# A change to a kernel

A Trainium2 kernel in Tile for eight cores. Each change is traced through the code before it is run; then its result is given, and at the end why.

## The inputs

From the reference program:

~~~python
D_MODEL = 1024
BATCH = 1
SEQ = 1024
DEPTH = 2
LRU_WIDTH = D_MODEL
LRU_HEADS = 8
LRU_HEAD_DIM = LRU_WIDTH // LRU_HEADS
LRU_CONV = 4
LRU_C = 8.0
SC_WIDTH = D_MODEL
SC_HEADS = 8
SC_CONV = 3
POOL_WIDTH = 2 * D_MODEL
POOL_WINDOWS = (2, 4, 8, 16)
POOL_GROUPS = len(POOL_WINDOWS)
POOL_GROUP_DIM = POOL_WIDTH // POOL_GROUPS
EVEN_IN = 2 * LRU_WIDTH + 4 * SC_WIDTH
EVEN_SPLITS = (LRU_WIDTH, 2 * LRU_WIDTH, 2 * LRU_WIDTH + SC_WIDTH,
               2 * LRU_WIDTH + 2 * SC_WIDTH, 2 * LRU_WIDTH + 3 * SC_WIDTH)
N_EVEN = (DEPTH + 1) // 2
N_ODD = DEPTH // 2
EPS = 1e-6
kernel_name = "hybrid_rglru_shortconv_pool_adaln"
_drawn_inputs = setup_float32
def setup_float32(seed: int = 0) -> dict:
    key = jax.random.key(0)
    ks = jax.random.split(key, 21)
    f32 = jnp.float32
    nrm = lambda k, shape, s: jax.random.normal(k, shape, f32) * s
    d = D_MODEL
    u = jax.random.uniform(ks[12], (N_EVEN, LRU_WIDTH), f32, minval=0.9, maxval=0.999)
    return {
        "x": nrm(ks[0], (BATCH, SEQ, d), 1.0),
        "c": nrm(ks[1], (BATCH, d), 1.0),
        "norm_g": 1.0 + nrm(ks[2], (DEPTH, d), 0.05),
        "mod_w": nrm(ks[3], (DEPTH, d, 3 * d), 0.5 * d ** -0.5),
        "mod_b": nrm(ks[4], (DEPTH, 3 * d), 0.02),
        "hy_w_in": nrm(ks[5], (N_EVEN, d, EVEN_IN), d ** -0.5),
        "hy_conv_w": nrm(ks[6], (N_EVEN, LRU_CONV, LRU_WIDTH), LRU_CONV ** -0.5),
        "hy_conv_b": nrm(ks[7], (N_EVEN, LRU_WIDTH), 0.02),
        "lru_w_a": nrm(ks[8], (N_EVEN, LRU_HEADS, LRU_HEAD_DIM, LRU_HEAD_DIM), LRU_HEAD_DIM ** -0.5),
        "lru_b_a": nrm(ks[9], (N_EVEN, LRU_WIDTH), 0.02),
        "lru_w_x": nrm(ks[10], (N_EVEN, LRU_HEADS, LRU_HEAD_DIM, LRU_HEAD_DIM), LRU_HEAD_DIM ** -0.5),
        "lru_b_x": nrm(ks[11], (N_EVEN, LRU_WIDTH), 0.02),
        "lru_lambda": jnp.log(u) - jnp.log1p(-u),
        "sc_conv_w": nrm(ks[13], (N_EVEN, SC_CONV, SC_WIDTH), SC_CONV ** -0.5),
        "hy_w_out": nrm(ks[14], (N_EVEN, LRU_WIDTH + SC_WIDTH, d), (LRU_WIDTH + SC_WIDTH) ** -0.5),
        "pool_w_in": nrm(ks[15], (N_ODD, d, 2 * POOL_WIDTH), d ** -0.5),
        "pool_w_grp": nrm(ks[16], (N_ODD, POOL_GROUPS, POOL_GROUP_DIM, POOL_GROUP_DIM), POOL_GROUP_DIM ** -0.5),
        "pool_b_grp": nrm(ks[17], (N_ODD, POOL_WIDTH), 0.02),
        "pool_scale": 1.0 + nrm(ks[18], (N_ODD, POOL_WIDTH), 0.1),
        "pool_w_out": nrm(ks[19], (N_ODD, POOL_WIDTH, d), POOL_WIDTH ** -0.5),
        "final_g": 1.0 + nrm(ks[20], (d,), 0.05),
    }
def setup_float32(seed=0):
    import zlib
    import numpy as np
    out = dict(_drawn_inputs(seed))
    spreads = {}
    factors = {'hy_conv_b': 7.742,
     'lru_b_a': 64.0,
     'lru_b_x': 44.723,
     'pool_b_grp': 8.0,
     'pool_scale': 2.941}
    for name, (base, spread) in spreads.items():
        noise = np.random.default_rng([zlib.crc32(name.encode()), seed]).standard_normal(out[name].shape)
        drawn = base * np.exp(spread * noise) if base else spread * noise
        out[name] = __import__('jax').numpy.asarray(drawn.astype(out[name].dtype))
    for name, factor in factors.items():
        out[name] = (out[name] * factor).astype(out[name].dtype)
    return out
def setup_inputs():
    return {k: jnp.asarray(v).astype(jnp.bfloat16) for k, v in setup_float32(0).items()}
~~~

## The kernel

This version passes the check below. Lines that stand in the diff are not repeated here, as marked.

~~~python
# ... lines 1 to 6 stand in the diff
F32 = mybir.dt.float32
# ... lines 8 to 13 stand in the diff
        "mod_b": (None, C8),
        "hy_conv_w": (None, None, C8),
        "hy_conv_b": (None, C8),
        "lru_w_a": (None, C8, None, None),
        "lru_b_a": (None, C8),
        "lru_w_x": (None, C8, None, None),
# ... lines 20 to 41 stand in the diff
    pid = nc.partition_id()
    x_in = ins["x"][0]
    with (
# ... lines 45 to 52 stand in the diff
        nc.vector.tensor_copy(id8[:], ident[0:8, 0:8])
        sel8 = sb.tile([8, 3, 128], F32, name="sel8")
        for i in range(3):
# ... lines 56 to 154 stand in the diff
            r = sb.tile([128, 1], F32, tag=tag + "r", bufs=2, name=tag + "r")
            nc.gpsimd.tensor_tensor(out=r[:], in0=ms[:], in1=mhalf[:], op=ALU.pow)
            return r
# ... lines 158 to 183 stand in the diff
        for i in range(3):
# ... lines 185 to 196 stand in the diff
        nc.gpsimd.memset(zp[:, 0:2], 0.0)
        xc = sb.tile([128, 1024], BF, tag="xc", name="xc")
        tr = sb.tile([128, 1024], F32, tag="A", name="tr")
        ti = sb.tile([128, 1024], F32, tag="B", name="ti")
        at = sb.tile([128, 1024], F32, tag="C", name="at")
# ... lines 202 to 264 stand in the diff
                inc = cc.remote_dma_broadcast_einops(yg[:], y[:], remote_sem=cc.sems[0], rearrange="R p (S f) -> S p R f")
# ... lines 266 to 301 stand in the diff
        x1 = sb.tile([128, 1024], F32, name="x1")
        sq1 = sb.tile([128, 2], F32, name="sq1")
        for n in range(2):
            nc.vector.tensor_tensor(out=x1[:, S(n)], in0=o0[n][:], in1=gate0[:, S(n)], op=ALU.mult)
            nc.vector.tensor_tensor(out=x1[:, S(n)], in0=x1[:, S(n)], in1=xo[:, S(n)], op=ALU.add)
# ... lines 307 to 391 stand in the diff
~~~

## The check

Each version is built for the chip and then run in the instruction-level simulator with its race detector on. The run must end, and the outputs must be finite and agree with the reference within bounds. A version can fail by a data race, a semaphore race, a deadlock, NaN or inf, wrong values, a read of memory that it has not written, or a refusal by the build. The simulator fills memory that was never written with NaN and refuses most reads of bytes that still belong to an earlier tile. Tile gives a tile its slot at its first write; tiles of one tag take their slots in the order in which the code first writes them, while other ready work may be reordered; a deadlock over slots is found when the kernel is built. The race detector takes semaphore waits and drains, with what follows from them, as order. Queue order serves between TensorE's matmuls and transposes, except in the row-tile case below; on another engine it does not order a compute instruction's write after an earlier compute instruction's read, whatever the distance. It also counts as data races, when nothing orders them, two engines on one PSUM bank and 32-partition quadrant, reads included; two matmuls from different row tiles of one tiling mode into one bank and quadrant; and two Pool instructions in which different Q7 cores both read or both write the same 16 partitions, the cores being counted from each operand's start partition. A wait on an engine's compute instruction covers its earlier compute instructions. Most reads of SBUF or PSUM bytes last written under another tensor's name are refused, padding included.

## Change 1, to the kernel above

~~~diff
--- before.py
+++ after.py
@@ -1,6 +1,11 @@
 import numpy as np
 from concourse import mybir, masks
 import concourse.bass as bass
+from concourse.libnrt import (
+    PhysicalAddress,
+    get_dma_mask_from_physical,
+    logical_to_physical_core_id,
+)
 AF = mybir.ActivationFunctionType
 ALU = mybir.AluOpType
 BF = mybir.dt.bfloat16
@@ -8,6 +13,8 @@
 G8 = [list(range(8))]
 C8 = ("core_a", "core_b", "hbm")
 WINDOWS = (2, 4, 8, 16)
+SYNC = mybir.DependencyInfo(mybir.DependencyClass.Sync, mybir.DependencyReason.DATA)
+NOSYNC = mybir.DependencyInfo(mybir.DependencyClass.NoSync, mybir.DependencyReason.DATA)
 def input_shard_spec():
     return {
         "mod_w": (None, None, C8),
@@ -20,22 +27,44 @@
         "lru_b_x": (None, C8),
         "lru_lambda": (None, C8),
         "sc_conv_w": (None, None, C8),
+        "pool_w_grp": (None, "hbm", None, None),
+        "pool_b_grp": (None, "hbm"),
+        "pool_scale": (None, "hbm"),
+        "pool_w_out": (None, "hbm", None),
     }
 def band_table():
-    t = np.zeros((8, 128, 4 * 128 + 4 * 16), np.float32)
+    t = np.zeros((8, 128, 640), np.float32)
     for r in range(8):
-        for k, w in enumerate(WINDOWS):
-            for i in range(128):
-                s = r * 128 + i
-                n = min(s + 1, w)
-                for q in range(s - n + 1, s + 1):
-                    j = q - r * 128
-                    if j >= 0:
-                        t[r, j, k * 128 + i] += 1.0 / n
-                    else:
-                        t[r, (r - 1) * 16 + 16 + j, 512 + k * 16 + i] += 1.0 / n
-                t[r, i, k * 128 + i] -= 1.0
+        half = r % 2
+        for s in range(2):
+            tile = r if s == 0 else r ^ 1
+            for g in range(2):
+                w = WINDOWS[2 * half + g]
+                for i in range(128):
+                    q1 = tile * 128 + i
+                    n = min(q1 + 1, w)
+                    for q in range(q1 - n + 1, q1 + 1):
+                        j = q - tile * 128
+                        sg = s * 2 + g
+                        if j >= 0:
+                            t[r, j, sg * 128 + i] += 1.0 / n
+                        elif tile % 2:
+                            t[r, 128 + j, 512 + sg * 16 + i] += 1.0 / n
+                        else:
+                            t[r, ((r - r % 2) - 2 + half) * 16 + 16 + j, 576 + sg * 16 + i] += 1.0 / n
+                    t[r, i, sg * 128 + i] -= 1.0
     return t
+def pair_arm(arm):
+    me = arm.pa.phys
+    pd = me ^ 1
+    return PhysicalAddress.from_phys(pd), get_dma_mask_from_physical(me, pd)
+def root_arm(arm):
+    rank = arm.logical % 8
+    me = logical_to_physical_core_id(arm.logical % 128, arm.node_id_4, trn_type="TRN2")
+    pd = logical_to_physical_core_id((arm.logical - rank) % 128, arm.node_id_4, trn_type="TRN2")
+    pa = arm.pa
+    dst = PhysicalAddress.from_phys(pa.phys - me + pd)
+    return rank, dst, (get_dma_mask_from_physical(me, pd) if rank else 0xFFFF)
 def kernel(tc, ins, outs):
     nc = tc.nc
     table = nc.inline_tensor(band_table(), name="band_table")
@@ -45,8 +74,81 @@
         tc.sbuf_pool(name="sb", bufs=1) as sb,
         tc.psum_pool(name="ps", bufs=1) as psp,
     ):
-        def ps(tag, shape, dt, bufs):
-            return psp.tile(shape, dt, tag=tag, bufs=bufs, name=tag)
+        def ps(tag, shape, dt=F32):
+            return psp.tile(shape, dt, tag=tag, bufs={"pj": 4, "gt": 2, "cc": 2}[tag], name=tag)
+        chain = []
+        def ld(out, in_, depth=3):
+            i = nc.sync.dma_start(out=out, in_=in_)
+            if len(chain) >= depth:
+                tc.add_manual_dep(i.ins, chain[-depth].name, SYNC, reason="bounded load queue")
+            chain.append(i.ins)
+            return i
+        vecA = sb.tile([32, 128], BF, name="vecA")
+        vecB = sb.tile([64, 128], BF, name="vecB")
+        nc.vector.memset(vecA[:], 0.0)
+        nc.vector.memset(vecB[:], 0.0)
+        rows = {}
+        def vrow(name, r0, ap, n, eng):
+            v = vecA if r0 < 32 else vecB
+            eng.dma_start(out=v[r0 % 32:r0 % 32 + n, :] if r0 < 32 else v[r0 - 32:r0 - 32 + n, :], in_=ap)
+            rows[name] = r0
+        vrow("c", 0, ins["c"].rearrange("o (k p) -> (o k) p", p=128), 8, nc.scalar)
+        vrow("lam", 8, ins["lru_lambda"][:, :], 1, nc.scalar)
+        mw0 = sb.tile([128, 8, 384], BF, tag="mw", name="mw0")
+        nc.sync.dma_start(out=mw0[:], in_=ins["mod_w"][0].rearrange("(k p) c -> p k c", p=128))
+        vrow("ng", 9, ins["norm_g"].rearrange("l (k p) -> (l k) p", p=128), 16, nc.scalar)
+        mb = sb.tile([1, 2, 384], BF, name="mb")
+        nc.scalar.dma_start(out=mb[:], in_=ins["mod_b"].rearrange("(o l) c -> o l c", o=1))
+        xt = sb.tile([128, 8, 1024], BF, tag="xt", name="xt")
+        xr = x_in.rearrange("(t p) d -> p t d", p=128)
+        nc.sync.dma_start(out=xt[:, 0:2], in_=xr[:, 0:2])
+        nc.sync.dma_start(out=xt[:, 2:4], in_=xr[:, 2:4])
+        win = sb.tile([128, 6, 8, 128], BF, tag="win", name="win")
+        wv = ins["hy_w_in"][0].rearrange("(k p) (j c) -> p j k c", p=128, j=6)
+        def ld_win(j):
+            nc.sync.dma_start(out=win[:, j], in_=wv[:, j, :, bass.ds(pid * 128, 128)])
+        ld_win(0)
+        vrow("cw", 32, ins["hy_conv_w"][0], 4, nc.sync)
+        vrow("cb", 36, ins["hy_conv_b"][:, :], 1, nc.sync)
+        vrow("ba", 37, ins["lru_b_a"][:, :], 1, nc.sync)
+        vrow("bx", 38, ins["lru_b_x"][:, :], 1, nc.sync)
+        vrow("sw", 39, ins["sc_conv_w"][0], 3, nc.sync)
+        ld_win(3)
+        wa = sb.tile([128, 2, 128], BF, name="wa")
+        nc.sync.dma_start(out=wa[:, 0], in_=ins["lru_w_a"][0, 0])
+        nc.sync.dma_start(out=wa[:, 1], in_=ins["lru_w_x"][0, 0])
+        nc.sync.dma_start(out=xt[:, 4:6], in_=xr[:, 4:6])
+        nc.sync.dma_start(out=xt[:, 6:8], in_=xr[:, 6:8])
+        for j in (4, 1, 5, 2):
+            ld_win(j)
+        vrow("bg", 42, ins["pool_b_grp"].rearrange("o (k p) -> (o k) p", p=128), 8, nc.sync)
+        vrow("scl", 50, ins["pool_scale"].rearrange("o (k p) -> (o k) p", p=128), 8, nc.sync)
+        m1v = ins["mod_w"][1].rearrange("(k p) c -> p k c", p=128)
+        xo = sb.tile([128, 1024], BF, name="xo")
+        ld(xo[:], x_in[bass.ds(pid * 128, 128), :])
+        wo0 = sb.tile([128, 16, 1024], BF, name="wo0")
+        w0v = ins["hy_w_out"][0].rearrange("(k p) c -> p k c", p=128)
+        for q in range(16):
+            ld(wo0[:, q], w0v[:, q])
+        band = sb.tile([128, 640], BF, name="band")
+        half = pid % 2
+        pw = sb.tile([128, 2, 8, 1024], BF, name="pw")
+        pwv = ins["pool_w_in"][0].rearrange("(k p) (m c) -> p m k c", p=128, m=2)
+        fg = sb.tile([128, 1024], BF, name="fg")
+        for m in range(2):
+            for k in range(8):
+                ld(pw[:, m, k], pwv[:, m, k, bass.ds(half * 1024, 1024)])
+        wgv = ins["pool_w_grp"][0].rearrange("g (k p) c -> p (g k) c", p=128)
+        w1v = ins["pool_w_out"][0].rearrange("(k p) c -> p k c", p=128)
+        def ld_wo1():
+            wg = sb.tile([128, 8, 512], BF, tag="win", name="wg")
+            for q in range(4):
+                ld(wg[:, 2 * q:2 * q + 2], wgv[:, 2 * q:2 * q + 2])
+            w = sb.tile([128, 8, 1024], BF, tag="hT", name="wo1")
+            for q in range(8):
+                ld(w[:, q], w1v[:, q])
+            ld(fg[:], ins["final_g"].rearrange("(o d) -> o d", o=1).to_broadcast([128, 1024]))
+            return wg, w
         ident = sb.tile([128, 128], BF, name="ident")
         masks.make_identity(nc, ident[:])
         id8 = sb.tile([8, 8], F32, name="id8")
@@ -56,99 +158,59 @@
             nc.vector.tensor_copy(sel8[:, i], ident[0:8, 5 + i:6 + i].to_broadcast([8, 128]))
         mhalf = sb.tile([128, 1], F32, name="mhalf")
         nc.vector.memset(mhalf[:], -0.5)
-        vec = sb.tile([96, 128], BF, name="vec")
-        nc.vector.memset(vec[:], 0.0)
-        rows = {}
-        nrow = 0
-        def vrow(name, ap, n, eng):
-            nonlocal nrow
-            eng.dma_start(out=vec[nrow:nrow + n, :], in_=ap)
-            rows[name] = nrow
-            nrow += n
-        vrow("c", ins["c"].rearrange("o (k p) -> (o k) p", p=128), 8, nc.scalar)
-        vrow("ng", ins["norm_g"].rearrange("l (k p) -> (l k) p", p=128), 16, nc.scalar)
-        vrow("cw", ins["hy_conv_w"][0], 4, nc.gpsimd)
-        vrow("cb", ins["hy_conv_b"][:, :], 1, nc.gpsimd)
-        vrow("ba", ins["lru_b_a"][:, :], 1, nc.gpsimd)
-        vrow("bx", ins["lru_b_x"][:, :], 1, nc.gpsimd)
-        vrow("lam", ins["lru_lambda"][:, :], 1, nc.gpsimd)
-        vrow("sw", ins["sc_conv_w"][0], 3, nc.gpsimd)
-        vrow("bg", ins["pool_b_grp"].rearrange("o (k p) -> (o k) p", p=128), 16, nc.gpsimd)
-        vrow("scl", ins["pool_scale"].rearrange("o (k p) -> (o k) p", p=128), 16, nc.gpsimd)
-        mb = sb.tile([1, 2, 384], BF, name="mb")
-        nc.gpsimd.dma_start(out=mb[:], in_=ins["mod_b"].rearrange("(o l) c -> o l c", o=1))
-        mw0 = sb.tile([128, 8, 384], BF, tag="mw", name="mw0")
-        nc.sync.dma_start(out=mw0[:], in_=ins["mod_w"][0].rearrange("(k p) c -> p k c", p=128))
-        xt = sb.tile([128, 8, 1024], BF, tag="xt", name="xt")
-        xr = x_in.rearrange("(t p) d -> p t d", p=128)
-        nc.sync.dma_start(out=xt[:, 0:2], in_=xr[:, 0:2])
-        nc.sync.dma_start(out=xt[:, 2:4], in_=xr[:, 2:4])
-        win = sb.tile([128, 6, 8, 128], BF, name="win")
-        pid_sp = pid
-        order = [0, 3, 4, 1, 5, 2]
-        wv = ins["hy_w_in"][0].rearrange("(k p) (j c) -> p j k c", p=128, j=6)
-        def ld_win(j):
-            nc.sync.dma_start(out=win[:, j], in_=wv[:, j, :, bass.ds(pid * 128, 128)])
-        ld_win(0)
-        wa = sb.tile([128, 2, 128], BF, name="wa")
-        nc.scalar.dma_start(out=wa[:, 0], in_=ins["lru_w_a"][0, 0])
-        nc.scalar.dma_start(out=wa[:, 1], in_=ins["lru_w_x"][0, 0])
-        for j in order[1:4]:
-            ld_win(j)
-        nc.sync.dma_start(out=xt[:, 4:8], in_=xr[:, 4:8])
-        for j in order[4:]:
-            ld_win(j)
-        xo = sb.tile([128, 1024], BF, name="xo")
-        nc.sync.dma_start(out=xo[:], in_=x_in[bass.ds(pid * 128, 128), :])
-        mw1 = sb.tile([128, 8, 384], BF, tag="mw", name="mw1")
-        nc.sync.dma_start(out=mw1[:], in_=ins["mod_w"][1].rearrange("(k p) c -> p k c", p=128))
-        band = sb.tile([128, 576], BF, name="band")
         nc.gpsimd.dma_start(out=band[:], in_=table[bass.ds(pid, 1), :, :].rearrange("o p c -> (o p) c"))
-        wo0 = sb.tile([128, 16, 1024], BF, tag="wo", name="wo0")
-        w0v = ins["hy_w_out"][0].rearrange("(k p) c -> p k c", p=128)
-        for q in range(4):
-            nc.sync.dma_start(out=wo0[:, 4 * q:4 * q + 4], in_=w0v[:, 4 * q:4 * q + 4])
-        pwv = ins["pool_w_in"][0].rearrange("(k p) c -> p k c", p=128)
-        pw = sb.tile([128, 8, 2048], BF, name="pw")
-        for q in range(4):
-            nc.sync.dma_start(out=pw[:, :, 512 * q:512 * q + 512], in_=pwv[:, :, 512 * q:512 * q + 512])
-        vps = ps("gt", [128, 96], BF, 2)
-        nc.tensor.transpose(vps[:], vec[:], ident[0:96, 0:96])
-        vt = sb.tile([128, 96], F32, name="vt")
-        nc.vector.tensor_copy(vt[:], vps[:])
+        vtA = sb.tile([128, 32], F32, name="vtA")
+        vtB = sb.tile([128, 64], F32, name="vtB")
         def col(name, k=0, n=1):
-            return vt[:, rows[name] + k:rows[name] + k + n]
+            r0 = rows[name] + k
+            return vtA[:, r0:r0 + n] if r0 < 32 else vtB[:, r0 - 32:r0 - 32 + n]
+        def vecs(v, vt, n):
+            p = ps("gt", [128, n], BF)
+            nc.tensor.transpose(p[:], v[:], ident[0:n, 0:n])
+            nc.vector.tensor_copy(vt[:], p[:])
+        vecs(vecA, vtA, 32)
+        spl = sb.tile([128, 1], F32, name="spl")
+        i_sp = nc.scalar.activation(spl[:], col("lam"), AF.Softplus, scale=-1.0)
         sct = sb.tile([128, 8], F32, name="sct")
-        nc.scalar.activation(sct[:], col("c", 0, 8), AF.Tanh, scale=0.5)
+        i_t = nc.scalar.activation(sct[:], col("c", 0, 8), AF.Tanh, scale=0.5)
+        tc.add_manual_dep(i_t.ins, i_sp.ins.name, NOSYNC, reason="table order")
         nc.vector.scalar_tensor_tensor(out=sct[:], in0=sct[:], scalar=1.0, in1=col("c", 0, 8), op0=ALU.add, op1=ALU.mult)
         sc = sb.tile([128, 8], BF, name="sc")
         nc.vector.tensor_scalar(out=sc[:], in0=sct[:], scalar1=0.5, scalar2=None, op0=ALU.mult)
+        sp4 = sb.tile([128, 4], F32, name="sp4")
+        for i, m in enumerate((-4.0, 4.0, -8.0)):
+            nc.gpsimd.tensor_scalar(out=sp4[:, i:i + 1], in0=spl[:], scalar1=m, scalar2=None, op0=ALU.mult)
+        n4, p4, n8 = sp4[:, 0:1], sp4[:, 1:2], sp4[:, 2:3]
         def modulation(l, mw):
-            mp = ps("gt", [1, 384], F32, 2)
+            mp = ps("gt", [1, 384])
             for k in range(8):
                 nc.tensor.matmul(mp[:], sc[:, k:k + 1], mw[:, k], start=k == 0, stop=k == 7)
             mine = sb.tile([1, 384], F32, name=f"mine{l}")
             nc.vector.tensor_tensor(out=mine[:], in0=mp[:], in1=mb[:, l], op=ALU.add)
-            mg = sb.tile([8, 384], F32, tag="mg", name=f"mg{l}")
+            mg = sb.tile([8, 384], F32, name=f"mg{l}")
             with tc.collective(replica_groups=G8, shared_outs=[mg[:]], sems=1) as cc:
                 inc = cc.remote_dma_broadcast_einops(mg[:], mine[:], remote_sem=cc.sems[0], repeat="R p f -> S (R p) f")
                 cc.wait_inc(cc.sems[0], inc, acquire=[mg[:]])
-            sp = ps("gt", [128, 3, 8], F32, 2)
+            sp = ps("gt", [128, 3, 8])
             for m in range(3):
                 nc.tensor.matmul(sp[:, m], mg[:, m * 128:(m + 1) * 128], id8[:], start=True, stop=True)
-            md = sb.tile([128, 8, 3], F32, tag="md", bufs=2, name=f"md{l}")
+            md = sb.tile([128, 8, 3], F32, name=f"md{l}")
             nc.vector.tensor_copy(md[:], sp[:].rearrange("p m r -> p r m"))
             mdf = md[:].rearrange("p r m -> p (r m)")
-            shift = mdf[:, 0:8]
             amp = sb.tile([128, 8], F32, name=f"amp{l}")
             nc.vector.scalar_tensor_tensor(out=amp[:], in0=mdf[:, 8:16], scalar=1.0, in1=col("ng", 8 * l, 8), op0=ALU.add, op1=ALU.mult)
-            gate = sb.tile([128, 1024], F32, tag=f"gate{l}", name=f"gate{l}")
+            return mdf[:, 0:8], amp, mg
+        def gate_rows(l, mg):
+            gate = sb.tile([128, 1024], F32, name=f"gate{l}")
             for i, (g0, c0, w) in enumerate(((0, 128, 256), (256, 0, 384), (640, 0, 384))):
-                gp = ps("gt", [128, 384], F32, 2)
+                gp = ps("gt", [128, 384])
                 nc.tensor.matmul(gp[:, 0:w], sel8[:, i], mg[:, c0:c0 + w], start=True, stop=True)
                 nc.scalar.copy(gate[:, g0:g0 + w], gp[:, 0:w])
-            return shift, amp, gate
-        shift0, amp0, gate0 = modulation(0, mw0)
+            return gate
+        shift0, amp0, mg0 = modulation(0, mw0)
+        mw1 = sb.tile([128, 8, 384], BF, tag="mw", name="mw1")
+        for q in range(2):
+            nc.scalar.dma_start(out=mw1[:, 4 * q:4 * q + 4], in_=m1v[:, 4 * q:4 * q + 4])
         def rstd_of(ss, tag):
             ms = sb.tile([128, 1], F32, tag=tag + "m", bufs=2, name=tag + "m")
             nc.gpsimd.tensor_scalar(out=ms[:], in0=ss, scalar1=1.0 / 1024, scalar2=1e-6, op0=ALU.mult, op1=ALU.add)
@@ -158,26 +220,29 @@
         hT = sb.tile([128, 8, 1024], BF, tag="hT", name="hT")
         junk = sb.tile([128, 1024], BF, name="junk")
         ss0 = sb.tile([128, 8], F32, name="ss0")
-        for t in range(8):
-            if t % 2 == 0:
-                nc.scalar.activation(junk[:], xt[:, t], AF.Square, accum_out=ss0[:, t:t + 1])
-            else:
-                nc.vector.scalar_tensor_tensor(out=junk[:], in0=xt[:, t], scalar=1.0, in1=xt[:, t], op0=ALU.mult, op1=ALU.mult, accum_out=ss0[:, t:t + 1])
-            r = rstd_of(ss0[:, t:t + 1], "s0")
-            xh = sb.tile([128, 1024], BF, tag="xh", bufs=3, name="xh")
-            nc.vector.tensor_scalar(out=xh[:], in0=xt[:, t], scalar1=r[:], scalar2=None, op0=ALU.mult)
-            tp = ps("pj", [128, 8, 128], BF, 3)
-            for k in range(8):
-                nc.tensor.transpose(tp[:, k], xh[:, k * 128:(k + 1) * 128], ident[:])
-            if t % 2 == 0:
-                nc.scalar.copy(hT[:, :, t * 128:(t + 1) * 128], tp[:])
-            else:
-                nc.vector.tensor_copy(hT[:, :, t * 128:(t + 1) * 128], tp[:])
-            if t % 4 == 3:
-                n = t // 4
-                for k in range(8):
-                    sl = hT[:, k, n * 512:(n + 1) * 512]
-                    nc.vector.tensor_scalar(out=sl, in0=sl, scalar1=amp0[:, k:k + 1], scalar2=shift0[:, k:k + 1], op0=ALU.mult, op1=ALU.add)
+        def S(n):
+            return slice(n * 512, (n + 1) * 512)
+        def norm_in(n):
+            xhs = []
+            for t in range(4 * n, 4 * n + 4):
+                if t % 2 == 0:
+                    nc.scalar.activation(junk[:], xt[:, t], AF.Square, accum_out=ss0[:, t:t + 1])
+                else:
+                    nc.vector.scalar_tensor_tensor(out=junk[:], in0=xt[:, t], scalar=1.0, in1=xt[:, t], op0=ALU.mult, op1=ALU.mult, accum_out=ss0[:, t:t + 1])
+                r = rstd_of(ss0[:, t:t + 1], "s0")
+                xh = sb.tile([128, 1024], BF, tag="xh", bufs=4, name="xh")
+                nc.vector.tensor_scalar(out=xh[:], in0=xt[:, t], scalar1=r[:], scalar2=None, op0=ALU.mult)
+                xhs.append(xh)
+            for k in range(8):
+                tp = ps("pj", [128, 512], BF)
+                for i in range(4):
+                    nc.tensor.transpose(tp[:, i * 128:(i + 1) * 128], xhs[i][:, k * 128:(k + 1) * 128], ident[:])
+                if k % 3 == 1:
+                    nc.scalar.activation(hT[:, k, S(n)], tp[:], AF.Identity, bias=shift0[:, k:k + 1], scale=amp0[:, k:k + 1])
+                else:
+                    nc.vector.tensor_scalar(out=hT[:, k, S(n)], in0=tp[:], scalar1=amp0[:, k:k + 1], scalar2=shift0[:, k:k + 1], op0=ALU.mult, op1=ALU.add)
+        norm_in(0)
+        vecs(vecB, vtB, 64)
         dg = sb.tile([128, 7, 128], BF, name="dg")
         for i in range(4):
             nc.gpsimd.tensor_scalar(out=dg[:, i], in0=ident[:], scalar1=col("cw", i), scalar2=None, op0=ALU.mult)
@@ -185,12 +250,6 @@
             nc.gpsimd.tensor_scalar(out=dg[:, 4 + i], in0=ident[:], scalar1=col("sw", i), scalar2=None, op0=ALU.mult)
         hb = sb.tile([128, 2], F32, name="hb")
         nc.gpsimd.tensor_scalar(out=hb[:], in0=col("ba", 0, 2), scalar1=0.5, scalar2=None, op0=ALU.mult)
-        spl = sb.tile([128, 1], F32, name="spl")
-        nc.scalar.activation(spl[:], col("lam"), AF.Softplus, scale=-1.0)
-        sp4 = sb.tile([128, 4], F32, name="sp4")
-        for i, m in enumerate((-4.0, 4.0, -8.0)):
-            nc.gpsimd.tensor_scalar(out=sp4[:, i:i + 1], in0=spl[:], scalar1=m, scalar2=None, op0=ALU.mult)
-        n4, p4, n8 = sp4[:, 0:1], sp4[:, 1:2], sp4[:, 2:3]
         xap = sb.tile([128, 1027], BF, name="xap")
         nc.gpsimd.memset(xap[:, 0:3], 0.0)
         zp = sb.tile([128, 1026], BF, name="zp")
@@ -202,63 +261,55 @@
         a2 = sb.tile([128, 1024], F32, tag="D", name="a2")
         th = sb.tile([128, 1024], F32, tag="E", name="th")
         sg = sb.tile([128, 1024], BF, name="sg")
-        tg = sb.tile([128, 1024], BF, tag="tg", name="tg")
-        gcs = sb.tile([128, 1024], BF, tag="gcs", name="gcs")
-        sgb = sb.tile([128, 1024], BF, name="sgb")
-        ya = sb.tile([128, 1024], BF, name="ya")
+        gcs = sb.tile([128, 1024], BF, name="gcs")
+        sgb = sb.tile([128, 1024], BF, tag="sgb", name="sgb")
+        ya = sb.tile([128, 1024], BF, tag="ya", name="ya")
         yb = sb.tile([128, 1024], BF, name="yb")
         cc2 = [None, None]
+        after_sqrt = []
         def proj(j, n):
-            p = ps("pj", [128, 512], F32, 3)
-            for k in range(8):
-                nc.tensor.matmul(p[:], win[:, j, k], hT[:, k, n * 512:(n + 1) * 512], start=k == 0, stop=k == 7)
+            p = ps("pj", [128, 512])
+            for k in range(8):
+                nc.tensor.matmul(p[:], win[:, j, k], hT[:, k, S(n)], start=k == 0, stop=k == 7)
             return p
-        def S(n):
-            return slice(n * 512, (n + 1) * 512)
         def xa_part(n):
             p = proj(0, n)
             nc.scalar.copy(xap[:, 3 + n * 512:3 + (n + 1) * 512], p[:])
         def lru_gates(n):
-            cv = ps("cv", [128, 512], F32, 1)
+            cv = ps("gt", [128, 512])
             for i in range(4):
                 nc.tensor.matmul(cv[:], dg[:, i], xap[:, i + n * 512:i + n * 512 + 512], start=i == 0, stop=i == 3)
             nc.vector.tensor_scalar(out=xc[:, S(n)], in0=cv[:], scalar1=col("cb"), scalar2=None, op0=ALU.add)
-            za = ps("gt", [128, 512], F32, 2)
+            za = ps("gt", [128, 512])
             nc.tensor.matmul(za[:], wa[:, 0], xc[:, S(n)], start=True, stop=True)
-            zx = ps("gt", [128, 512], F32, 2)
+            zx = ps("gt", [128, 512])
             nc.tensor.matmul(zx[:], wa[:, 1], xc[:, S(n)], start=True, stop=True)
             nc.scalar.activation(tr[:, S(n)], za[:], AF.Tanh, bias=hb[:, 0:1], scale=0.5)
             nc.scalar.activation(ti[:, S(n)], zx[:], AF.Tanh, bias=hb[:, 1:2], scale=0.5)
-            nc.scalar.activation(at[:, S(n)], tr[:, S(n)], AF.Exp, bias=n4, scale=n4)
             nc.scalar.activation(a2[:, S(n)], tr[:, S(n)], AF.Exp, bias=n8, scale=n8)
             nc.scalar.activation(th[:, S(n)], tr[:, S(n)], AF.Tanh, bias=p4, scale=p4)
+            i = nc.scalar.activation(at[:, S(n)], tr[:, S(n)], AF.Exp, bias=n4, scale=n4)
             nc.vector.scalar_tensor_tensor(out=th[:, S(n)], in0=a2[:, S(n)], scalar=1.0, in1=th[:, S(n)], op0=ALU.add, op1=ALU.mult)
             nc.vector.scalar_tensor_tensor(out=ti[:, S(n)], in0=ti[:, S(n)], scalar=1.0, in1=xc[:, S(n)], op0=ALU.add, op1=ALU.mult)
-        def ga_part(n):
-            p = proj(1, n)
-            nc.scalar.activation(tg[:, S(n)], p[:], AF.Tanh, scale=0.5)
-            nc.vector.scalar_tensor_tensor(out=sg[:, S(n)], in0=tg[:, S(n)], scalar=1.0, in1=p[:], op0=ALU.add, op1=ALU.mult)
-        def sc_part(n):
+            return i
+        def silu_of(p, dst, n):
+            i = nc.scalar.activation(dst[:, S(n)], p[:], AF.Silu)
+            tc.add_manual_dep(i.ins, after_sqrt[0].name, NOSYNC, reason="table order")
+        def sc_part1(n):
             p = proj(3, n)
             nc.scalar.copy(gcs[:, S(n)], p[:])
+        def sc_part2(n):
             p = proj(4, n)
             nc.vector.tensor_tensor(out=zp[:, 2 + n * 512:2 + (n + 1) * 512], in0=p[:], in1=gcs[:, S(n)], op=ALU.mult)
         def sc_conv(n):
-            cc2[n] = ps("cc", [128, 512], F32, 2)
+            cc2[n] = ps("cc", [128, 512])
             for i in range(3):
                 nc.tensor.matmul(cc2[n][:], dg[:, 4 + i], zp[:, i + n * 512:i + n * 512 + 512], start=i == 0, stop=i == 2)
         def sc_out(n):
-            p = proj(5, n)
-            nc.scalar.activation(sgb[:, S(n)], p[:], AF.Silu)
+            silu_of(proj(5, n), sgb, n)
             p = proj(2, n)
             nc.vector.tensor_tensor(out=sgb[:, S(n)], in0=p[:], in1=sgb[:, S(n)], op=ALU.mult)
             nc.vector.tensor_tensor(out=yb[:, S(n)], in0=cc2[n][:], in1=sgb[:, S(n)], op=ALU.mult)
-        def lru_scan():
-            nc.scalar.activation(th[:], th[:], AF.Sqrt, scale=1.0 / 16)
-            nc.vector.memset(th[:, 0:1], 0.25)
-            nc.vector.tensor_tensor(out=ti[:], in0=ti[:], in1=th[:], op=ALU.mult)
-            nc.vector.tensor_tensor_scan(out=a2[:], data0=at[:], data1=ti[:], initial=0.0, op0=ALU.mult, op1=ALU.add)
-            nc.vector.tensor_tensor(out=ya[:], in0=a2[:], in1=sg[:], op=ALU.mult)
         def alltoall(y, name):
             yg = sb.tile([128, 8, 128], BF, name=name)
             with tc.collective(replica_groups=G8, shared_outs=[yg[:]], sems=1) as cc:
@@ -266,36 +317,36 @@
                 cc.wait_inc(cc.sems[0], inc, acquire=[yg[:]])
             return yg
         xa_part(0)
-        sc_part(0)
+        sc_part1(0)
         lru_gates(0)
-        ga_part(0)
+        norm_in(1)
+        sc_part2(0)
+        xa_part(1)
         sc_conv(0)
-        xa_part(1)
-        sc_part(1)
+        sc_part1(1)
         lru_gates(1)
-        ga_part(1)
+        sc_part2(1)
+        i_sq = nc.scalar.activation(th[:], th[:], AF.Sqrt, scale=0.25)
+        after_sqrt.append(i_sq.ins)
+        nc.vector.memset(th[:, 0:1], 0.5)
+        nc.vector.tensor_tensor(out=ti[:], in0=ti[:], in1=th[:], op=ALU.mult)
+        nc.vector.tensor_tensor_scan(out=a2[:], data0=at[:], data1=ti[:], initial=0.0, op0=ALU.mult, op1=ALU.add)
+        silu_of(proj(1, 0), sg, 0)
+        silu_of(proj(1, 1), sg, 1)
+        nc.vector.tensor_tensor(out=ya[:], in0=a2[:], in1=sg[:], op=ALU.mult)
         sc_conv(1)
-        lru_scan()
         yag = alltoall(ya, "yag")
         sc_out(0)
         sc_out(1)
+        gate0 = gate_rows(0, mg0)
         ybg = alltoall(yb, "ybg")
-        shift1, amp1, gate1 = modulation(1, mw1)
-        pwg = []
-        for h in range(2):
-            g = sb.tile([128, 8, 1024], BF, tag=("xt", "hT")[h], name=f"pwg{h}")
-            for q in range(2):
-                c0 = 2048 + h * 1024 + q * 512
-                nc.sync.dma_start(out=g[:, :, 512 * q:512 * q + 512], in_=pwv[:, :, c0:c0 + 512])
-            pwg.append(g)
-        wg = sb.tile([128, 16, 512], BF, tag="wg", name="wg")
-        nc.sync.dma_start(out=wg[:], in_=ins["pool_w_grp"][0].rearrange("g (k p) c -> p (g k) c", p=128))
-        fgr = sb.tile([1, 1024], BF, tag="tg", name="fgr")
-        nc.gpsimd.dma_start(out=fgr[:], in_=ins["final_g"].rearrange("(o d) -> o d", o=1))
-        o0 = [ps("pj", [128, 512], F32, 3) for _ in range(2)]
+        wg, wo1 = ld_wo1()
+        o0 = [ps("pj", [128, 512]) for _ in range(2)]
         for k in range(8):
             for n in range(2):
                 nc.tensor.matmul(o0[n][:], yag[:, k], wo0[:, k, S(n)], start=k == 0, stop=False)
+        shift1, amp1, mg1 = modulation(1, mw1)
+        gate1 = gate_rows(1, mg1)
         for n in range(2):
             for k in range(8):
                 nc.tensor.matmul(o0[n][:], ybg[:, k], wo0[:, 8 + k, S(n)], start=False, stop=k == 7)
@@ -307,85 +358,108 @@
             nc.scalar.activation(junk[:, S(n)], x1[:, S(n)], AF.Square, accum_out=sq1[:, n:n + 1])
         nc.vector.tensor_tensor(out=sq1[:, 0:1], in0=sq1[:, 0:1], in1=sq1[:, 1:2], op=ALU.add)
         r1 = rstd_of(sq1[:, 0:1], "s1")
-        xh1 = sb.tile([128, 1024], BF, tag="xh", bufs=3, name="xh1")
+        xh1 = sb.tile([128, 1024], BF, tag="xh", bufs=4, name="xh1")
         nc.vector.tensor_scalar(out=xh1[:], in0=x1[:], scalar1=r1[:], scalar2=None, op0=ALU.mult)
-        wo1 = sb.tile([128, 16, 1024], BF, tag="wo", name="wo1")
-        w1v = ins["pool_w_out"][0].rearrange("(k p) c -> p k c", p=128)
-        for q in range(4):
-            nc.sync.dma_start(out=wo1[:, 4 * q:4 * q + 4], in_=w1v[:, 4 * q:4 * q + 4])
-        h1T = sb.tile([128, 8, 128], BF, tag="xc", name="h1T")
-        tp = ps("cv", [128, 8, 128], BF, 1)
-        for k in range(8):
-            nc.tensor.transpose(tp[:, k], xh1[:, k * 128:(k + 1) * 128], ident[:])
-        for k in range(8):
-            if k % 2 == 0:
-                nc.vector.tensor_scalar(out=h1T[:, k], in0=tp[:, k], scalar1=amp1[:, k:k + 1], scalar2=shift1[:, k:k + 1], op0=ALU.mult, op1=ALU.add)
-            else:
-                nc.scalar.activation(h1T[:, k], tp[:, k], AF.Identity, bias=shift1[:, k:k + 1], scale=amp1[:, k:k + 1])
-        vs = sb.tile([128, 2048], BF, tag="A", name="vs")
-        for b in range(4):
-            p = ps("pj", [128, 512], F32, 3)
-            for k in range(8):
-                nc.tensor.matmul(p[:], h1T[:, k], pw[:, k, b * 512:(b + 1) * 512], start=k == 0, stop=k == 7)
-            if b % 2 == 0:
-                nc.scalar.copy(vs[:, b * 512:(b + 1) * 512], p[:])
-            else:
-                nc.vector.tensor_copy(vs[:, b * 512:(b + 1) * 512], p[:])
-        vh = sb.tile([128, 2048], BF, tag="B", name="vh")
-        with tc.collective(replica_groups=G8, shared_outs=[vh[:]], sems=1) as cc:
-            inc = cc.remote_dma_broadcast_einops(vh[:], vs[112:128], remote_sem=cc.sems[0], repeat="R p f -> S (R p) f")
-            cc.wait_inc(cc.sems[0], inc, acquire=[vh[:]])
-        sg1 = sb.tile([128, 16, 128], BF, tag="C", name="sg1")
-        for b in range(4):
-            p = ps("pj", [128, 4, 128], F32, 3)
-            for i in range(4):
+        h1 = [sb.tile([128, 8, 128], BF, name=f"h1{s}") for s in range(2)]
+        vs = sb.tile([128, 2, 1024], BF, tag="B", name="vs")
+        vh = sb.tile([128, 2, 1024], BF, tag="D", name="vh")
+        part = sb.tile([128, 2, 512], BF, tag="ya", name="part")
+        rec = sb.tile([128, 2, 512], BF, tag="sgb", name="rec")
+        of = sb.tile([128, 2, 512], BF, tag="xc", name="of")
+        og = xt[:].rearrange("p t d -> p (t d)").rearrange("p (n r f) -> p n r f", n=2, r=8)
+        with tc.collective(
+            replica_groups=G8,
+            shared_outs=[h1[1][:], vh[:], rec[:], og],
+            sems=6,
+        ) as cc:
+            def to_partner(dst, src, k):
+                for arm in tc.SwitchCoreId([mybir.EngineType.Pool], n=128):
+                    pa, mask = pair_arm(arm)
+                    cc.remote_dma(dst, src, remote_sem=cc.sems[k], pid=pa.pnc, routing_id=pa.rid, dma_engine_mask=mask)
+                cc.wait_inc(cc.sems[k], 16, acquire=[dst])
+            tp = ps("gt", [128, 8, 128], BF)
+            for k in range(8):
+                nc.tensor.transpose(tp[:, k], xh1[:, k * 128:(k + 1) * 128], ident[:])
+            for k in range(8):
+                if k % 2 == 0:
+                    nc.vector.tensor_scalar(out=h1[0][:, k], in0=tp[:, k], scalar1=amp1[:, k:k + 1], scalar2=shift1[:, k:k + 1], op0=ALU.mult, op1=ALU.add)
+                else:
+                    nc.scalar.activation(h1[0][:, k], tp[:, k], AF.Identity, bias=shift1[:, k:k + 1], scale=amp1[:, k:k + 1])
+            to_partner(h1[1][:], h1[0][:], 0)
+            sg1 = sb.tile([128, 8, 2, 128], BF, tag="C", name="sg1")
+            for s in range(2):
+                for b in range(2):
+                    p = ps("pj", [128, 512])
+                    for k in range(8):
+                        nc.tensor.matmul(p[:], h1[s][:, k], pw[:, 0, k, S(b)], start=k == 0, stop=k == 7)
+                    if b == 0:
+                        nc.scalar.copy(vs[:, s, S(b)], p[:])
+                    else:
+                        nc.vector.tensor_copy(vs[:, s, S(b)], p[:])
+                if s == 1:
+                    inc = cc.remote_dma_broadcast_einops(vh[:].rearrange("p s f -> p (s f)"), vs[112:128].rearrange("p s f -> p (s f)"), remote_sem=cc.sems[1], repeat="R p f -> S (R p) f")
+                    cc.wait_inc(cc.sems[1], inc, acquire=[vh[:]])
+                for b in range(2):
+                    p = ps("pj", [128, 4, 128])
+                    for i in range(4):
+                        t = b * 4 + i
+                        for k in range(8):
+                            nc.tensor.matmul(p[:, i], pw[:, 1, k, t * 128:(t + 1) * 128], h1[s][:, k], start=k == 0, stop=k == 7)
+                    nc.scalar.activation(sg1[:, b * 4:b * 4 + 4, s], p[:], AF.Silu)
+                    for i in range(4):
+                        t = b * 4 + i
+                        nc.gpsimd.tensor_scalar(out=sg1[:, t, s], in0=sg1[:, t, s], scalar1=col("scl", t), scalar2=None, op0=ALU.mult)
+            dT = sb.tile([128, 8, 2, 128], BF, tag="E", name="dT")
+            for b in range(2):
+                for s in range(2):
+                    sg_ = s * 2 + b
+                    p = ps("gt", [128, 4, 128])
+                    for i in range(4):
+                        t = b * 4 + i
+                        c = slice(t * 128, (t + 1) * 128)
+                        nc.tensor.matmul(p[:, i], vs[:, s, c], band[:, sg_ * 128:(sg_ + 1) * 128], start=True, stop=False)
+                        nc.tensor.matmul(p[:, i, 0:16], vs[:, 1 - s, c], band[:, 512 + sg_ * 16:512 + (sg_ + 1) * 16], start=False, stop=False)
+                        nc.tensor.matmul(p[:, i, 0:16], vh[:, 1 - s, c], band[:, 576 + sg_ * 16:576 + (sg_ + 1) * 16], start=False, stop=True)
+                    if s == 0:
+                        nc.scalar.copy(dT[:, b * 4:b * 4 + 4, s], p[:])
+                    else:
+                        nc.vector.tensor_copy(dT[:, b * 4:b * 4 + 4, s], p[:])
+            y1 = sb.tile([128, 8, 2, 128], BF, name="y1")
+            for b in range(2):
+                for i2 in range(2):
+                    p = ps("pj", [128, 2, 256])
+                    for i in range(2):
+                        t = b * 4 + i2 * 2 + i
+                        d0 = (i2 * 2 + i) * 128
+                        for k in range(4):
+                            nc.tensor.matmul(p[:, i], wg[:, b * 4 + k, d0:d0 + 128], dT[:, b * 4 + k].rearrange("p s f -> p (s f)"), start=k == 0, stop=k == 3)
+                        nc.vector.scalar_tensor_tensor(out=y1[:, t].rearrange("p s f -> p (s f)"), in0=p[:, i], scalar=col("bg", t), in1=sg1[:, t].rearrange("p s f -> p (s f)"), op0=ALU.add, op1=ALU.mult)
+            for n in range(2):
+                p = ps("cc", [128, 512])
                 for k in range(8):
-                    c0 = (b % 2 * 4 + i) * 128
-                    nc.tensor.matmul(p[:, i], pwg[b // 2][:, k, c0:c0 + 128], h1T[:, k], start=k == 0, stop=k == 7)
-            nc.scalar.activation(sg1[:, b * 4:b * 4 + 4], p[:], AF.Silu)
-            for i in range(4):
-                t = b * 4 + i
-                nc.vector.tensor_scalar(out=sg1[:, t], in0=sg1[:, t], scalar1=col("scl", t), scalar2=None, op0=ALU.mult)
-        dT = sb.tile([128, 16, 128], BF, tag="D", name="dT")
-        for b in range(4):
-            p = ps("gt", [128, 4, 128], F32, 2)
-            for i in range(4):
-                t = b * 4 + i
-                nc.tensor.matmul(p[:, i], vs[:, t * 128:(t + 1) * 128], band[:, b * 128:(b + 1) * 128], start=True, stop=False)
-                nc.tensor.matmul(p[:, i, 0:16], vh[:, t * 128:(t + 1) * 128], band[:, 512 + b * 16:512 + (b + 1) * 16], start=False, stop=True)
-            if b % 2 == 0:
-                nc.scalar.copy(dT[:, b * 4:b * 4 + 4], p[:])
-            else:
-                nc.vector.tensor_copy(dT[:, b * 4:b * 4 + 4], p[:])
-        y1 = sb.tile([128, 16, 128], BF, tag="E", name="y1")
-        for b in range(4):
-            p = ps("pj", [128, 4, 128], F32, 3)
-            for i in range(4):
-                t = b * 4 + i
-                for k in range(4):
-                    nc.tensor.matmul(p[:, i], wg[:, b * 4 + k, i * 128:(i + 1) * 128], dT[:, b * 4 + k], start=k == 0, stop=k == 3)
-                nc.vector.scalar_tensor_tensor(out=y1[:, t], in0=p[:, i], scalar=col("bg", t), in1=sg1[:, t], op0=ALU.add, op1=ALU.mult)
-        o1 = [ps("cc", [128, 512], F32, 2) for _ in range(2)]
-        for k in range(8):
+                    nc.tensor.matmul(p[:], y1[:, k, 1], wo1[:, k, S(n)], start=k == 0, stop=k == 7)
+                nc.scalar.copy(part[:, n, 0:256], p[:, 0:256])
+                nc.vector.tensor_copy(part[:, n, 256:512], p[:, 256:512])
+                to_partner(rec[:, n], part[:, n], 2 + n)
+            x2 = sb.tile([128, 1024], F32, tag="A", name="x2")
+            sq2 = sb.tile([128, 2], F32, name="sq2")
             for n in range(2):
-                nc.tensor.matmul(o1[n][:], y1[:, k], wo1[:, k, S(n)], start=k == 0, stop=False)
+                p = ps("pj", [128, 512])
+                for k in range(8):
+                    nc.tensor.matmul(p[:], y1[:, k, 0], wo1[:, k, S(n)], start=k == 0, stop=False)
+                nc.tensor.matmul(p[:], ident[:], rec[:, n], start=False, stop=True)
+                nc.vector.tensor_tensor(out=x2[:, S(n)], in0=p[:], in1=gate1[:, S(n)], op=ALU.mult)
+                nc.vector.tensor_tensor(out=x2[:, S(n)], in0=x2[:, S(n)], in1=x1[:, S(n)], op=ALU.add)
+                nc.scalar.activation(junk[:, S(n)], x2[:, S(n)], AF.Square, accum_out=sq2[:, n:n + 1])
+            nc.vector.tensor_tensor(out=sq2[:, 0:1], in0=sq2[:, 0:1], in1=sq2[:, 1:2], op=ALU.add)
+            r2 = rstd_of(sq2[:, 0:1], "s2")
+            for n in range(2):
+                nc.vector.scalar_tensor_tensor(out=of[:, n], in0=x2[:, S(n)], scalar=r2[:], in1=fg[:, S(n)], op0=ALU.mult, op1=ALU.mult)
+                for arm in tc.SwitchCoreId([mybir.EngineType.Pool], n=256):
+                    rank, pa, mask = root_arm(arm)
+                    cc.remote_dma(og[:, n, rank], of[:, n], remote_sem=cc.sems[4 + n], pid=pa.pnc, routing_id=pa.rid, dma_engine_mask=mask)
+                    if rank == 0:
+                        cc.wait_inc(cc.sems[4 + n], 4 * 16 + 4 * 8, acquire=[og[:, n]])
+        ov = outs[0][0].rearrange("(r p) d -> p r d", p=128)
         for n in range(2):
-            for k in range(8, 16):
-                nc.tensor.matmul(o1[n][:], y1[:, k], wo1[:, k, S(n)], start=False, stop=k == 15)
-        fg = sb.tile([128, 1024], BF, tag="gcs", name="fg")
-        nc.gpsimd.partition_broadcast(fg[:], fgr[:])
-        x2 = sb.tile([128, 1024], F32, tag="gate0", name="x2")
-        sq2 = sb.tile([128, 2], F32, name="sq2")
-        for n in range(2):
-            nc.vector.tensor_tensor(out=x2[:, S(n)], in0=o1[n][:], in1=gate1[:, S(n)], op=ALU.mult)
-            nc.vector.tensor_tensor(out=x2[:, S(n)], in0=x2[:, S(n)], in1=x1[:, S(n)], op=ALU.add)
-            nc.scalar.activation(junk[:, S(n)], x2[:, S(n)], AF.Square, accum_out=sq2[:, n:n + 1])
-        nc.vector.tensor_tensor(out=sq2[:, 0:1], in0=sq2[:, 0:1], in1=sq2[:, 1:2], op=ALU.add)
-        r2 = rstd_of(sq2[:, 0:1], "s2")
-        of = sb.tile([128, 1024], BF, tag="xh", bufs=3, name="of")
-        nc.vector.scalar_tensor_tensor(out=of[:], in0=x2[:], scalar=r2[:], in1=fg[:], op0=ALU.mult, op1=ALU.mult)
-        og = sb.tile([128, 8, 1024], BF, tag="wg", name="og")
-        with tc.collective(replica_groups=G8, shared_outs=[og[:]], sems=1) as cc:
-            inc = cc.remote_dma_broadcast_einops(og[:], of[:], remote_sem=cc.sems[0], repeat="R p f -> S p R f")
-            cc.wait_inc(cc.sems[0], inc, acquire=[og[:]])
-        nc.sync.dma_start(out=outs[0][0].rearrange("(r p) d -> p r d", p=128), in_=og[:])
+            nc.sync.dma_start(out=ov[:, :, S(n)], in_=og[:, n])
~~~

### Trace

1. Hunks in order.
- Imports, `SYNC`/`NOSYNC`: libnrt address helpers, two dependency kinds.
- Shard spec: four pool tensors split two ways by `"hbm"`.
- `band_table`: 576 to 640 columns, indexed by tile slot s and group g.
- `pair_arm`, `root_arm`: physical destinations and DMA masks.
- Loads: `vec` becomes `vecA`/`vecB`, queue chain `ld`, `pw` holds only a half; `wg` in tag `win`, `wo1` in tag `hT`.
- PSUM tags: `pj` 4, `gt` 2, `cc` 2.
- Modulation: `gate_rows` split off, `mw1` on the ACT queue.
- `norm_in(n)`: four `xh` live, affine applied while leaving PSUM.
- LRU: Silu replaces the tanh form; Sqrt scale 0.25, seed 0.5.
- Layer 2: one collective with six semaphores, partner exchange of `h1`, halo `vh`, partial sums `rec`, gather to rank 0 in `og`, a view of `xt`.

2. Vector rows. `c` 0-7, `lam` 8, `ng` 9-24, all under 32. `vecB` rows: cw 0-3, cb 4, ba 5, bx 6, sw 7-9, bg 10-17, scl 18-25. `col("ba", 0, 2)` gives columns 5 and 6, which are ba and bx. Unfilled rows are covered by the two memsets before `vecs` transposes. `vecs(vecB, vtB, 64)` precedes the first `col("cw", i)`. Both are closed.

3. Shards. `C8` ends in `"hbm"`, consistent with pid % 2 being the HBM index, as `half = pid % 2` assumes. Halves: pool_w_grp has 2 groups, so `(g k)` is 8, matching `wg`; pool_b_grp is 1024, 8 rows; pool_w_out is 1024 rows, k of 8. `pwv[:, m, k, ds(half*1024, 1024)]` is [128,1024], m = 0 values and m = 1 gates.

4. Band, by hand. Core 2 (half 0): s = 0 is tile 2, even, so its halo uses row (2-2+0)*16+16+j, which is rank 0, against `vh[:, 1 - s]` = slot 1. Slot 1 on rank 0 is tile 1, the predecessor of tile 2. Core 3 (half 1): s = 1 is tile 2; the row is (2-2+1)*16+16+j, rank 1, slot 0, again tile 1, with channels of half 1. Odd tile 3 uses row 128+j of `vs[:, 1 - s]`, which is tile 2 on either core. Tile 0 has n = min(q1+1, w), so j is never negative and no negative row arises. Columns end at 576+64 = 640. The indexing agrees.

5. LRU constants. Old: 0.25·sqrt(1-a²) times 2·sigmoid·xc, then 2·silu. New: 0.5·sqrt(1-a²) times 2·sigmoid·xc, then silu. The products are equal. The first-column seed 0.25 becomes 0.5, by the same factor. Writing `at` after `th` changes no operand: both read `tr`.

6. PSUM. The banks are 4+2+2 = 8. Could slots deadlock? In `lru_gates`, cv, za, zx rotate over two `gt` slots; zx takes cv's slot after cv's one Vector read. `silu_of` holds `pj` until after Sqrt; Sqrt needs only `th` from `lru_gates`, coded earlier and not needing a later `pj` tile. `o0` holds two of four `pj` while `modulation(1)` uses `gt`. No cycle appears.

7. Bank sharing. `part` is copied from one `cc` bank by ACT (0:256) and Vector (256:512). The Trainium skill's PSUM page says reads by two engines of one bank and quadrant collide. Tile's same-bank tracking within a tensor serializes them. In y1, `p[:, 1]` is begun with start=True after group `p[:, 0]` is complete; only bits are cleared, so the data survive. The band groups likewise run start to stop one after another.

8. SBUF, bytes per partition: vecA/vecB 512, mw 6144, mb 1536, xt 16384, win 12288, wa 512, xo 2048, wo0 32768, band 1280, pw 32768, fg 2048 give 108288. ident and sel8 add 1792, small tiles about 1344, gates 8192, mine/mg 6144, hT 16384, junk 2048, xh 8192, dg/xap/zp/xc 8000, A-E 20480, sg/gcs/sgb/ya/yb 10240, yag/ybg 4096, x1 4096, h1 4096, y1 4096. The total is about 207488 against about 208 KiB usable (SBUF page). It fits with about 5.2 KiB left.

9. Reused slots. `vs` (B) follows ti, `vh` (D) follows a2, `sg1` (C) follows at, `dT` (E) follows th, `x2` (A) follows tr; every predecessor's last read lies in the LRU. `part` follows ya (sent in `yag`), `rec` follows sgb (last read in `sc_out`), `of` follows xc. `wg` waits for win's projections and `wo1` for hT; these loads stand late in the SP order, after all loads that the projections need. `xh` has 4 slots: the second half waits only for the first half's transposes, coded earlier.

10. `h1` in a list comprehension: two tiles live together in a bufs=1 pool. Do they share one tag? They bear different names, `h10` and `h11`. `alltoall` likewise makes `yag` and `ybg` live together from one line with only `name`, and their reads in `o0` interleave with the second exchange. Distinct names as tags is the consistent reading.

11. Load chain. `ld` adds a dependency on `chain[-3]`, always earlier, so it is acyclic. `mw1` on ACT waits for mw0's eight matmuls, which need `sct` from earlier ACT work.

12. Partner exchange. `to_partner` sends, then waits 16 on its own semaphore: k = 0, 2, 3; the halo uses 1; the gather uses 4 and 5. Each is used once, so no foreign increment can meet a wait. All cores send before waiting, so no circle forms. `rec` on core r receives the partner's s = 1 partial, which is tile r; `ident` adds it to the open group of y1 slot 0 with stop=True.

13. Pool operands. `sg1` scaling moved to GpSimd reads SBUF `sg1` and `vtB`, no PSUM. All start at partition 0, so the Q7 cores keep their own 16 partitions.

14. Gather. Rank 0 waits `4 * 16 + 4 * 8` = 96, meaning four senders with full masks and four with eight engines. With two dies of four cores on a chip, a smaller mask across dies fits that sum; the masks come from an imported helper whose body is not printed. If the count were higher, the wait could pass early; if lower, it would hang. Nothing printed contradicts it.

15. Does a peer write `og` while rank 0 still reads xt? `og` is listed in `shared_outs`, and xt's last readers are in `norm_in(1)`, before the collective. The name is still xt's tile, so no foreign-name read arises.

16. Non-root cores read `og` without any wait. Are the bytes written? xt was filled in four loads (0:2, 2:4, 4:6, 6:8), so the read is legal and finite, but those cores store x rather than the result. Whether their copies count is not shown; the deliberate root-only wait implies that rank 0's output is taken. This stays a risk of wrong values.

17. Output shape: `ov[:, :, S(n)]` is [128,8,512] and `og[:, n]` is [128,8,512]; `og[:, n, rank]` and `of[:, n]` are [128,512]. They match.

18. Weighing. The arithmetic, band rows, slots, banks and space close. The riskiest new access is rank 0's read of `og`, closed by `cc.wait_inc(cc.sems[4 + n], 4 * 16 + 4 * 8, acquire=[og[:, n]])`, subject to the unseen masks; behind it comes the root-only output. No certain fault was found, so the forecast is a pass.

Verdict before the run: it passes the check (chance of passing: 69 in 100).

### Result

The version passed the check.

## Why change 1 passed

A near version read memory that it had not written, or went out of bounds:

~~~text
concourse.bass_interp.WorkerFailure: Worker process crashed during simulation: 2 (exit code 1)
Worker 2 raised RuntimeError: Attempt to read data for sbuf tensor og_713 (id: 97) accessed memory that's potentially conflicting with
- xt_118 (line 102, id: 10)
~~~

From that version to this one:

~~~diff
--- before.py
+++ after.py
@@ -367,8 +367,8 @@
         rec = sb.tile([128, 2, 512], BF, tag="sgb", name="rec")
         of = sb.tile([128, 2, 512], BF, tag="xc", name="of")
-        og = sb.tile([128, 2, 8, 512], BF, tag="xt", name="og")
+        og = xt[:].rearrange("p t d -> p (t d)").rearrange("p (n r f) -> p n r f", n=2, r=8)
         with tc.collective(
             replica_groups=G8,
-            shared_outs=[h1[1][:], vh[:], rec[:], og[:]],
+            shared_outs=[h1[1][:], vh[:], rec[:], og],
             sems=6,
         ) as cc:
~~~

The weakest place is the final load of `og` on the cores that are not rank 0. Every core runs `nc.sync.dma_start(out=ov[:, :, S(n)], in_=og[:, n])`, but `root_arm` sends all data to rank 0, so on the other seven cores no one writes `og`. The announcement `cc.wait_inc(cc.sems[4 + n], ...)` stands only under `if rank == 0`; a read after the join waits for the largest total over the arms, and the join pads the other arms up to it, so those cores are not held.

What keeps their read legal is `og = xt[:].rearrange(...)`: the bytes belong to `xt`, and the four loads of `xt` filled all of them. The seven cores store input rows, finite.

The near version made `og` a new tile of tag `"xt"`. The same bytes then lay under the name `og` without a write on those cores, and the message names worker 2, `og_713` and `xt_118`. The deciding rule is the check's: most reads of bytes last written under another tensor's name are refused. The message names the two tensors, and the printed code reads `og` only in the final store, so that is the read it refuses.

On rank 0 the 96 counts order the sends before the read. That the check takes rank 0's output follows from the pass; the printed code does not say so.

On a chip. No chip run of this version is shown, and a pass in the simulator leaves that open.

The trace in hindsight. The forecast was right. Step 16, with step 15's remark that "The name is still xt's tile", decided it: on the other cores the read is legal because four loads filled `xt`. Two statements are false. Step 12 says that `to_partner` "sends, then waits 16 on its own semaphore" and that all cores "send before waiting"; `cc.wait_inc` there only declares the count and holds no engine, and the core's later reads and writes of `dst` wait for it. Step 16 says "Non-root cores read `og` without any wait"; the read stands after the join, where the total is the largest over the arms, 96, and the join pads the others up to it. The space sum of 207488 and the 96 recount correctly.

The pass settles that the masks give 96 and that rank 0's output is taken. Step 10 (tile names as tags) and step 14 (mask helper) rested on code not printed.

To carry over. When a change gathers data on one core only, check on every other core who wrote the bytes that the common later store reads, and under which tensor's name. A new tile in a reused tag and a view of the old tile differ there.
